# A change to a kernel

A Trainium2 kernel in raw Bass. Each change is traced through the code before it is run; then its result is given, and at the end why.

## The inputs

From the reference program:

~~~python
D_MODEL = 1024
BATCH = 1
SEQ = 256
DEPTH = 2
DEC_BATCH = 8
DEC_SEQ = 16
PAST_LEN = 256
CHUNK = 64
N_A = DEPTH // 2
N_B = DEPTH - N_A
GMLP_BLOCK = 128
D_GATE = 2 * D_MODEL
N_SG = 8
SG_W = D_GATE // N_SG
N_HEADS = 8
NOPE_DIM = 64
ROPE_DIM = 32
V_DIM = 64
Q_RANK = 384
KV_RANK = 256
ROPE_THETA = 10000.0
Q_BLOCK = 128
SCALE = (NOPE_DIM + ROPE_DIM) ** -0.5
N_EGROUPS = 4
EXPERTS_PER_GROUP = 4
N_EXPERTS = N_EGROUPS * EXPERTS_PER_GROUP
TOP_K = 2
D_EXPERT = 512
EPS = 1e-6
NEG = -1e30
kernel_name = 'yoco_gmlp_mla_hmoe_stream_step'
~~~

The reference program's inputs, by name, type and shape:

~~~text
x_prompt: float32 [1, 256, 1024]
x_sample: float32 [8, 16, 1024]
cache_ckv: float32 [8, 256, 256]
cache_krope: float32 [8, 256, 32]
norm_mix: float32 [2, 1024]
norm_ffn: float32 [2, 1024]
gm_w_in: float32 [1, 1024, 4096]
gm_b_in: float32 [1, 4096]
gm_ln_g: float32 [1, 2048]
gm_ln_b: float32 [1, 2048]
gm_w_s: float32 [1, 8, 128, 128]
gm_b_s: float32 [1, 8, 128]
gm_w_out: float32 [1, 2048, 1024]
gm_b_out: float32 [1, 1024]
kv_norm: float32 [1024]
w_dkv: float32 [1024, 288]
kv_a_norm: float32 [256]
k_rope_norm: float32 [32]
w_uk: float32 [256, 8, 64]
w_uv: float32 [256, 8, 64]
k_nope_norm: float32 [64]
w_dq: float32 [1, 1024, 384]
q_a_norm: float32 [1, 384]
w_uq: float32 [1, 384, 8, 96]
q_nope_norm: float32 [1, 64]
q_rope_norm: float32 [1, 32]
w_o: float32 [1, 512, 1024]
moe_w_group: float32 [2, 1024, 4]
moe_b_group: float32 [2, 4]
moe_w_expert: float32 [2, 1024, 16]
moe_b_expert: float32 [2, 16]
moe_w1: float32 [2, 16, 1024, 512]
moe_w3: float32 [2, 16, 1024, 512]
moe_w2: float32 [2, 16, 512, 1024]
~~~

## The kernel

This version passes the check below. Parts that the changes do not touch are left out, as marked.

~~~python
from contextlib import ExitStack
import numpy as np
import concourse.bass as bass
from concourse import mybir
ALU = mybir.AluOpType
ACT = mybir.ActivationFunctionType
AX = mybir.AxisListType
F32 = mybir.dt.float32
F32R = mybir.dt.float32r
I32 = mybir.dt.int32
U32 = mybir.dt.uint32
P = 128
TILES = 3
SAMPLE = 2
TOK = TILES * P
D = 1024
KD = D // P
# ... lines 18 to 21 left out
SEQ, DECB, DECS, PAST = 256, 8, 16, 256
CHUNK = 64
HEADS, NOPE, ROPE, VD = 8, 64, 32, 64
QK = NOPE + ROPE
QR, KVR = 384, 256
SCALE = QK ** -0.5
NG, EPG = 4, 4
NE = NG * EPG
DE = 512
KE = DE // P
EPS = 1e-6
BIG = 1e30
NEG = -1e30
SLOTS = 2 * TOK
# ... lines 36 to 41 stand in the diff
V_STORED, LAT_STORED = 16, 16 + 96
M_MOE = [N_IN + N_OUT, N_IN + N_OUT + 3 * NE]
C_ID, C_UP, C_ONE = 0, 128, 256
# ... lines 45 to 49 left out
C_OWN = C_HEADS + 224
C_EPS = C_OWN + 240
C_SLOT = C_EPS + 1
CONST_W = C_SLOT + CAP
# ... lines 54 to 75 left out
def build(nc, A, O):
    top = ExitStack()
    with top:
        def sem(name):
            return top.enter_context(nc.semaphore(name))
        def sb(name, shape, dt=F32, scope=top):
            return scope.enter_context(nc.sbuf_tensor(name, shape, dt))
        xrows = nc.dram_tensor("moe_xrows", (ROWS, D), F32, kind="Internal").ap()
        yrows = nc.dram_tensor("moe_yrows", (ROWS, D), F32, kind="Internal").ap()
        h = sb("h", [P, TILES, D])
        const = sb("const", [P, CONST_W])
        ident, upper, ones = const[:, C_ID:C_ID + P], const[:, C_UP:C_UP + P], const[:, C_ONE:C_ONE + P]
        with ExitStack() as before:
            raw = sb("raw", [P, 3, WCOL], F32, before)
# ... lines 90 to 95 left out
        ps = top.enter_context(nc.psum_tensor("ps", [P, 8, 512], F32))
        raw_loaded = [sem(f"raw_loaded{i}") for i in range(6)]
        wh_ready, wl_ready, w_used = sem("wh_ready"), sem("wl_ready"), sem("w_used")
        dve_step, act_step = sem("dve_step"), sem("act_step")
        steps = {"dve": 0, "act": 0}
        def dve_link(v, ins):
            steps["dve"] += 1
            ins.then_inc(dve_step, 1)
            v.wait_ge(dve_step, steps["dve"])
# ... lines 105 to 117 left out
        def root(a, x):
            roots["ms_a"] += 1
            a.wait_ge(ms_ready, roots["ms_a"])
            nc.scalar.activation(x, x, ACT.Sqrt).then_inc(rms_ready, 1)
# ... lines 122 to 168 left out
        ln_c, squares = ln_rows[:, 0:2], ln_rows[:, 2]
# ... lines 170 to 198 left out
        def gm_sync(sp):
# ... lines 200 to 207 left out
            for m in range(1, N_IN + N_OUT):
# ... lines 209 to 211 left out
                dst = raw_in(m % 2) if m < N_IN else raw_out(m % 2)
# ... lines 213 to 552 left out
        moe = ExitStack()
# ... lines 554 to 564 left out
        with ExitStack() as before:
            spare = sb("moe_spare", [P, 2, D], F32, before)
        xsplit = [[sb(f"moe_x{p}{i}", [P, KD, CAP], F32R, moe) for p in "hl"] for i in range(2)]
        sil = sb("moe_silu", [CAP, DE], F32, moe)
        hid = sb("moe_hidden", [CAP, DE], F32, moe)
        hth, htl = sb("moe_hTh", [P, KE, CAP], F32R, moe), sb("moe_hTl", [P, KE, CAP], F32R, moe)
        rows = sb("moe_rows", [P, 4, D], F32, moe)
# ... lines 572 to 576 left out
        pick = sb("rt_pick", [P, 2, TILES, NE], F32, moe)
        tmp = sb("rt_tmp", [P, TILES, NE], F32, moe)
        best = sb("rt_best", [P, 6, TILES], F32, moe)
        ex = sb("rt_exp", [P, TILES, NG + 1], F32, moe)
        wts = sb("rt_weight", [P, 2, TILES], F32, moe)
        picked = sb("rt_picked", [P, TILES + 1, NE], F32R, moe)
        spot = sb("rt_spot", [P, TILES, NE], F32, moe)
# ... lines 584 to 587 left out
        dst = sb("rt_dst", [P, 2 * TILES], F32, moe)
        dst_i = sb("rt_dst_i", [P, TILES * 2], U32, moe)
        first_i = sb("rt_first_i", [P, NE], I32, moe)
        with ExitStack() as before:
            squares_junk = sb("rt_squares", [P, D], F32, before)
        hot = sb("rt_hot", [P, 2, TILES, CAP], F32, moe)
        ov = sb("rt_over", [P, 4, NE], F32, moe)
        ovb = sb("rt_over_block", [P, EXTRA, NE], F32, moe)
# ... lines 596 to 604 stand in the diff
        rt_exp, rt_picked, rt_rank = sem("rt_expd"), sem("rt_pickd"), sem("rt_rankd")
        rt_hot = sem("rt_hotd")
        rt_dst, rt_table, scattered = sem("rt_dstd"), sem("rt_table"), sem("scattered")
        x_loaded = [sem("x_loaded0"), sem("x_loaded1")]
        xT_done, xh_ready, xl_ready = sem("xT_done"), sem("xh_ready"), sem("xl_ready")
        silu_done, hid_done = sem("silu_done"), sem("hid_done")
# ... lines 611 to 616 stand in the diff
                eng.wait_ge(s, n)
        SLOT = [[2, 3, 4, 5, 0, 1], [0, 3, 4, 5, 1, 2]]
        RAW_BASE = [N_IN // 2 + N_OUT // 2] * 2 + [1] + [0] * 3
        def raw_count(l, slot, q):
# ... lines 621 to 626 left out
        def moe_sync(sp, l):
            m0, E0, S = M_MOE[l], NE * l, SLOT[l]
            def load(name, e, j, slot):
                if not (isinstance(j, int) and j < 6):
                    sp.wait_ge(w_used, m0 + j - 5)
                sp.dma_start(moe_w_view(w_raw[slot], KE if name == "moe_w2" else KD),
                             w_in_expert(l, name, e)).then_inc(raw_loaded[slot], 16)
            if l == 0:
# ... lines 635 to 640 left out
                sp.wait_ge(w_used, m0 - 1)
                load("moe_w2", 0, 4, S[4])
                sp.wait_ge(w_used, m0)
# ... lines 644 to 668 left out
            n_over = sp.value_load(ovt_i[0:1, 2 * EXTRA:2 * EXTRA + 1], min_val=0, max_val=EXTRA)
            sp.sem_inc(s["st"], 16)
            with sp.Fori(0, EXTRA) as i:
# ... lines 672 to 679 stand in the diff
                        sp.dma_start(moe_w_view(raw[:, slot, :], KE if slot == 2 else KD),
# ... lines 681 to 697 stand in the diff
        def is_last(e):
            return isinstance(e, int) and e == NE - 1
# ... lines 700 to 717 stand in the diff
                g.dma_start(rows[0:CAP, par, :], xrows[bass.ds(row, CAP), :]).then_inc(x_loaded[par], 16)
            for e in range(2, 4):
                load_x(e, e % 2)
# ... lines 721 to 731 stand in the diff
            t_ = tmp[:, :, 0:n]
            w = const[:, C_RANKW:C_RANKW + n].unsqueeze(1).to_broadcast(shape)
            dve_link(v, nc.vector.tensor_reduce(value, x, AX.X, ALU.max))
            dve_link(v, nc.vector.tensor_tensor(t_, x, value.unsqueeze(2).to_broadcast(shape), ALU.is_equal))
# ... lines 736 to 738 left out
        def by_slice(x, n):
            return x.rearrange("q (p k) -> q k p", k=n)
# ... lines 741 to 746 left out
        def route_vector(v, l):
# ... lines 748 to 780 left out
            shape = [P, TILES, NE]
# ... lines 782 to 799 left out
        def expert_hot(v, e):
            shape = [P, TILES, CAP]
# ... lines 802 to 882 left out
        def moe_split_h(a, l, j, hi, r, q):
            slot = SLOT[l][r]
            a.wait_ge(raw_loaded[slot], 16 * raw_count(l, slot, q))
            if isinstance(j, int) and j < 3:
                a.wait_ge(w_used, M_MOE[l] - (1 if l == 0 and j == 0 else 0))
            else:
                a.wait_ge(w_used, M_MOE[l] + j - 2)
            nc.scalar.activation(w_hi[hi][:], w_raw[slot], ACT.Copy).then_inc(wh_ready, 1)
        def moe_split_l(v, l, j, hi, r):
# ... lines 892 to 899 stand in the diff
            E0 = NE * l
            def x_high(e, par):
                a.wait_ge(xT_done, E0 + e + 1)
                nc.scalar.activation(x_part(xsplit[par][0]), x_banks(), ACT.Copy).then_inc(xh_ready, 1)
            def hidden_high(e):
                a.wait_ge(hT_done, E0 + e + 1)
                nc.scalar.activation(hth[:], ps[:, BH, 0:KE * CAP].rearrange("p (k t) -> p k t", t=CAP), ACT.Copy
                                     ).then_inc(hh_ready, 1)
            def y_copy(e, par):
# ... lines 909 to 920 stand in the diff
            def step(e, par, m):
                a.wait_ge(w_used, M_MOE[l] + (1 if is_first(e) else 3 * e))
                at_least(a, hid_done, E0 + e)
                nc.scalar.activation(sil[:], ps[0:CAP, BA], ACT.Silu).then_inc(silu_done, 1)
                if not is_first(e):
                    hidden_high(e - 1)
# ... lines 927 to 933 stand in the diff
                    moe_split_h(a, l, 4, 1, 4, 0)
                else:
                    moe_split_h(a, l, 3 * e + 3, 0, 0 if par else 3, m + par)
# ... lines 937 to 959 stand in the diff
        def moe_vector(v, l):
            E0 = NE * l
            def x_low(e, par):
                v.wait_ge(xh_ready, E0 + e + 1)
                nc.vector.tensor_tensor(x_part(xsplit[par][1]), x_banks(), x_part(xsplit[par][0]).bitcast(F32),
                                        ALU.subtract).then_inc(xl_ready, 1)
            def hidden_low(e):
                v.wait_ge(hh_ready, E0 + e + 1)
                nc.vector.tensor_tensor(htl[:], ps[:, BH, 0:KE * CAP].rearrange("p (k t) -> p k t", t=CAP),
                                        hth[:].bitcast(F32), ALU.subtract).then_inc(hl_ready, 1)
# ... lines 970 to 974 left out
            def step(e, par, m):
                if not is_first(e):
                    hidden_low(e - 1)
                moe_split_l(v, l, *([3, 0, 3] if is_first(e) else [3 * e + 2, 2, 5 if par else 2]))
                v.wait_ge(w_used, M_MOE[l] + (2 if is_first(e) else 3 * e + 1))
                v.wait_ge(silu_done, E0 + e + 1)
                nc.vector.tensor_tensor(hid[:].rearrange("q (k p) -> q k p", k=KE), by_slice(sil[:], KE), by_slice(ps[0:CAP, BB], KE),
                                        ALU.mult).then_inc(hid_done, 1)
                if is_last(e):
                    return
                x_low(e + 1, 1 - par)
                if is_first(e):
                    moe_split_l(v, l, 4, 1, 4)
# ... lines 988 to 1008 stand in the diff
            def transpose_x(e, par):
                pe.wait_ge(x_loaded[par], 112 * l + 8 * (e - par))
                at_least(pe, xl_ready, E0 + e)
                for k in range(KD):
                    last = nc.tensor.transpose(ps[:, BX + k // 4, (k % 4) * CAP:(k % 4 + 1) * CAP],
                                               rows[0:CAP, par, k * P:(k + 1) * P], ident[0:CAP, 0:CAP])
                last.then_inc(xT_done, 1)
# ... lines 1016 to 1020 left out
            def transpose_hidden(e):
                pe.wait_ge(hid_done, E0 + e + 1)
# ... lines 1023 to 1027 left out
            def product_y(e, j, hi, r):
                pe.wait_ge(hl_ready, E0 + e + 1)
                at_least(pe, y_out, E0 + e)
                wh, wl = moe_w_view(w_hi[hi][:], KE), moe_w_view(w_lo[SLOT[l][r]], KE)
# ... lines 1032 to 1038 stand in the diff
                        last = nc.tensor.matmul(ps[:, BX + k // 4, (k % 4) * CAP:(k % 4 + 1) * CAP], rows[:, t, k * P:(k + 1) * P],
                                                hot[:, e, t], start=t == 0, stop=t == TILES - 1)
                last.then_inc(xT_done, 1)
            gather_x(0)
            def step(e, par, m):
                f = is_first(e)
                pe.wait_ge(xl_ready, E0 + e + 1)
                at_least(pe, silu_done, E0 + e)
                product_x(e, par, *([0, 0, 0] if f else [3 * e - 1, 2, 2 if par else 5]), BA).then_inc(w_used, 1)
                if not f:
                    transpose_hidden(e - 1)
                at_least(pe, hid_done, E0 + e)
                product_x(e, par, *([1, 1, 1] if f else [3 * e, 0, 3 if par else 0]), BB).then_inc(w_used, 1)
                if f:
                    gather_x(1)
                elif not is_last(e):
# ... lines 1055 to 1063 stand in the diff
            with pe.Fori(0, EXTRA) as i:
                with pe.If(n_over > i):
# ... lines 1066 to 1084 stand in the diff
                    for c in range(2):
                        for k in range(KE):
                            last = nc.tensor.matmul(ps[0:CAP, BY + c], rows[:, 3, k * CAP:(k + 1) * CAP],
                                                    moe_w_view(raw[:, 2], KE)[:, k, c * 512:c * 512 + 512],
# ... lines 1089 to 1095 left out
        w_uk = sb("at_w_uk", [P, 2, HEADS * NOPE], F32, at)
# ... lines 1097 to 1102 left out
        gain2 = sb("at_gain", [P, D], F32, at)
# ... lines 1104 to 1112 left out
        ast = sb("at_stat", [P, 64], F32, at)
# ... lines 1114 to 1132 left out
        w_dkv = raw[:, 0, 0:KD * (KVR + ROPE)].rearrange("p (k n) -> p k n", k=KD)
# ... lines 1134 to 1137 left out
        cT = raw[:, 2, uq_end:uq_end + 512].rearrange("p (a s t) -> p a s t", a=2, s=2)
        sq = raw[:, 2, uq_end + 512:uq_end + 1024]
        w_o = raw[:, 2, :].rearrange("p (k n) -> p k n", k=4)
# ... lines 1141 to 1148 stand in the diff
        sm_s, sm_step, sm_max, sm_exp, sm_rsum, sm_p, sm_pT, sm_pTc, sm_pc, sm_pcc = map(
            sem, ["sm_s", "sm_step", "sm_maxd", "sm_expd", "sm_rsum", "sm_p", "sm_pT", "sm_pTc", "sm_pc", "sm_pcc"])
        sm_o, pads_zeroed = sem("sm_o"), sem("pads_zeroed")
        at_xn, at_xT, at_xc, at_proj, at_projc = map(sem, ["at_xn", "at_xTd", "at_xc", "at_proj", "at_projc"])
# ... lines 1153 to 1157 left out
        at_v, at_kcat, at_KT, at_kT = sem("at_v"), sem("at_kcatd"), sem("at_KT"), sem("at_kTd")
        at_sc, at_p1, at_e, at_p2, at_PTc, at_pv, at_o = map(
# ... lines 1160 to 1165 stand in the diff
                step(2 * i + 1, 1)
                step(2 * i + 2, 0)
            step(n - 1, 1)
        def load_cached(sp, half):
            n = slice(8 * half, 8 * half + 8)
            sp.dma_start(cst[:, n, 0:KVR], A["cache_ckv"].rearrange("b (t p) r -> p (b t) r", p=P)[:, n]
                         ).then_inc(ld_cache[half], 16)
# ... lines 1173 to 1193 stand in the diff
            g.dma_start(g_kr[:], A["k_rope_norm"].rearrange("(a n) -> a n", a=1).partition_broadcast(P)).then_inc(ld_atg, 16)
            g.dma_start(g_qa[:], A["q_a_norm"].partition_broadcast(P)).then_inc(ld_atg, 16)
            g.dma_start(g_qr[:], A["q_rope_norm"].partition_broadcast(P)).then_inc(ld_atg, 16)
# ... lines 1197 to 1212 left out
        def scale_rows(v, x, a, b, st, gain_row=None):
            y = x[:, :, a:b]
            shape = [P, x.shape[1], b - a]
# ... lines 1216 to 1234 left out
        def at_vector(v):
            inverse_rms(v, work[:, 0])
            v.wait_ge(ld_kvg, 32)
            for t in range(TILES):
                if t:
                    v.wait_ge(at_xT, 2 * t)
# ... lines 1241 to 1249 stand in the diff
            v.wait_ge(ld_atg, 96)
            v.wait_ge(at_projc, 2 * TILES)
# ... lines 1252 to 1256 left out
            scale_rows(v, cq_all, 0, QR, ast[:, 6:9], g_qa[:]).then_inc(at_cqn, 1)
            dve_link(v, nc.vector.tensor_tensor(g_qk[0:NOPE, 2:3], g_qk[0:NOPE, 0:1], g_qk[0:NOPE, 1:2], ALU.mult))
            dve_link(v, scale_rows(v, c_all, 0, KVR, ast[:, 0:3], g_kva[:]))
            dve_link(v, scale_rows(v, c_all, KVR, KVR + ROPE, ast[:, 3:6], g_kr[:]))
            cos3 = const[:, C_COS:C_COS + 48].rearrange("p (t c) -> p t c", t=TILES)
# ... lines 1262 to 1267 stand in the diff
                v.wait_ge(at_qc, t + 1)
                j = work[:, 0, 0:HEADS * QK].rearrange("p (h n) -> p h n", h=HEADS)
                dve_link(v, nc.vector.tensor_tensor(j, q_sb[:, t], q_sb[:, t], ALU.mult))
                for a_, b_, c_ in ((0, NOPE, 10), (NOPE, QK, 34)):
                    st = ast[:, c_ + HEADS * t:c_ + HEADS * (t + 1)]
# ... lines 1273 to 1280 left out
            shape = [P, TILES, HEADS, 16]
# ... lines 1282 to 1286 left out
            nc.vector.tensor_scalar(new_rinv[:], ps[:, 7, 0:P], 1.0 / NOPE, EPS, ALU.mult, ALU.add).then_inc(nw_rinv, 1)
            for t in range(2):
                prompt_softmax(v, t)
            def step(b, par):
                v.wait_ge(sm_exp, b + 1)
                nc.vector.reciprocal(sst[:, par, 2:3], sst[:, par, 2:3]).then_inc(sm_rsum, 1)
                v.wait_ge(sm_rsum, b + 1)
                nc.vector.tensor_scalar(s_sb[:, par], s_sb[:, par], sst[:, par, 2:3], None, ALU.mult).then_inc(sm_p, 1)
                if not (isinstance(b, int) and b == DECB - 1):
                    scores(v, b + 1, 1 - par)
# ... lines 1297 to 1310 left out
        def mean_squares(v, half):
            v.wait_ge(ch_ssq, 4 * half + 4)
            nc.vector.tensor_scalar(rinv[:, 4 * half:4 * half + 4, 0:KC], ps[:, 6:8].rearrange("p b (x k) -> p (b x) k", x=2),
                                    1.0 / NOPE, EPS, ALU.mult, ALU.add).then_inc(ch_rms, 1)
        def inverse_key_rms(v, half):
            v.wait_ge(ch_rinv, half + 1)
            x = rinv[:, 4 * half:4 * half + 4, 0:KC]
            dve_link(v, nc.vector.reciprocal(x, x))
        def scores(v, b, par):
# ... lines 1320 to 1328 left out
            own = const[:, bass.ds(C_OWN + P - DECS - DECS * b, P)]
# ... lines 1330 to 1348 left out
        def softmax(v, t, x, shape):
            m, s = rmax[:], rsum[:]
            dve_link(v, nc.vector.tensor_reduce(m, x, AX.X, ALU.max))
            nc.vector.tensor_tensor(x, x, m.unsqueeze(2).to_broadcast(shape), ALU.subtract).then_inc(at_p1, 1)
# ... lines 1353 to 1355 left out
            nc.vector.tensor_tensor(x, x, s.unsqueeze(2).to_broadcast(shape), ALU.mult).then_inc(at_p2, 1)
        at_ps = sem("at_ps")
        def prompt_softmax(v, t):
# ... lines 1359 to 1368 left out
            own = slice(t * P, (t + 1) * P)
# ... lines 1370 to 1379 left out
            v.wait_ge(at_pv, t + 1)
            o3 = ps[:, 6:8].rearrange("p b (h x q) -> p (b h) x q", h=2, x=2)
# ... lines 1382 to 1412 stand in the diff
                        a.wait_ge(at_proj, t)
                    nc.scalar.activation(work[:, 2 + i].rearrange("p (b n) -> p b n", b=2), ps[:, 2 * i:2 * i + 2],
                                         ACT.Copy).then_inc(at_xc, 1)
# ... lines 1416 to 1423 stand in the diff
            for t in range(TILES):
                a.wait_ge(at_cqT, t + 1)
                if t:
                    a.wait_ge(at_qd, t)
                nc.scalar.activation(cqT[:], ps[:, 6, 0:QR].rearrange("p (k t) -> p k t", k=3), ACT.Copy).then_inc(at_cqTc, 1)
# ... lines 1429 to 1434 left out
            nc.scalar.activation(cTn[:].rearrange("p s k -> p (s k)"), ps[:, 6, 0:2 * P], ACT.Copy).then_inc(nw_copy, 1)
            nc.scalar.activation(krT[NOPE:QK, DECB, 0:P], ps[NOPE:QK, 6, 2 * P:3 * P], ACT.Copy).then_inc(nw_copy, 1)
# ... lines 1437 to 1463 left out
            def step(b, par):
                a.wait_ge(sm_max, b + 1)
                nc.scalar.activation(s_sb[:, par], s_sb[:, par], ACT.Exp, bias=sst[:, par, 1:2], scale=SCALE,
                                     accum_out=sst[:, par, 2:3]).then_inc(sm_exp, 1)
                a.wait_ge(sm_pT, b + 1)
                nc.scalar.activation(psT[:, par], ps[:, 4 + par, 0:KALL], ACT.Copy).then_inc(sm_pTc, 1)
                a.wait_ge(sm_pc, b + 1)
                nc.scalar.activation(pcT[:, :, :, bass.ds(b, 1), :].rearrange("p s h a q -> p s h (a q)"),
                                     ps[:, 6 + par, 0:2 * P].rearrange("p (s h q) -> p s h q", s=2, h=HEADS),
                                     ACT.Copy).then_inc(sm_pcc, 1)
# ... lines 1474 to 1478 left out
        def roots_of_keys(a, half):
            a.wait_ge(ch_rms, half + 1)
            x = rinv[:, 4 * half:4 * half + 4, 0:KC]
            nc.scalar.activation(x, x, ACT.Sqrt).then_inc(ch_rinv, 1)
# ... lines 1483 to 1485 left out
        def key_tiles(a):
# ... lines 1487 to 1496 left out
            for n in range(NEW):
# ... lines 1498 to 1500 left out
                nc.scalar.activation(vp[:, n], ps[:, 3], ACT.Copy).then_inc(at_v, 1)
# ... lines 1502 to 1505 left out
                a.wait_ge(at_ms, n + 1)
                nc.scalar.activation(kst[:, n], kst[:, n], ACT.Sqrt).then_inc(at_rt, 1)
# ... lines 1508 to 1522 stand in the diff
                        nc.tensor.transpose(ps[:, 0, s * KC + i * P:s * KC + (i + 1) * P], row[:, s * P:(s + 1) * P], ident)
                    last = nc.tensor.transpose(ps[0:QK, 1, i * P:(i + 1) * P], row[:, KVR - NOPE:], ident)
                last.then_inc(ch_T, 1)
            def sum_squares(b, par):
                pe.wait_ge(ch_sq, 2 * b + 2)
                out = ps[:, 6 + b % 4 // 2, (b % 2) * KC:(b % 2 + 1) * KC]
                for hp in range(4):
                    last = nc.tensor.matmul(out, head_sums(hp), sqT[:, par, hp * KC:(hp + 1) * KC], start=hp == 0, stop=hp == 3)
                last.then_inc(ch_ssq, 1)
# ... lines 1532 to 1543 stand in the diff
                    for s in range(2):
                        last = nc.tensor.matmul(ps[:, 2 + hp // 2, (hp % 2) * KC:(hp % 2 + 1) * KC],
                                                w_uk[:, s, hp * P:(hp + 1) * P],
                                                cTs[:, b, s],
# ... lines 1548 to 1558 stand in the diff
                    pe.wait_ge(at_xn, 2 * t + i + 1)
# ... lines 1560 to 1567 left out
                for i, (w, n) in enumerate(((w_dkv, KVR + ROPE), (w_dq, QR))):
                    for k in range(KD):
# ... lines 1570 to 1579 stand in the diff
            pe.wait_ge(ch_rms, 2)
# ... lines 1581 to 1599 left out
            nc.tensor.transpose(ps[0:QK, 6, 2 * P:3 * P], c_sb[:, SAMPLE, KVR - NOPE:], ident).then_inc(nw_product, 1)
# ... lines 1601 to 1667 left out
            def step(b, par):
                if 0 < b < DECB - 1:
                    sample_scores(b + 1, 1 - par)
                pe.wait_ge(sm_p, b + 1)
                for c in range(3):
                    last = nc.tensor.transpose(ps[:, 4 + par, c * P:(c + 1) * P], s_sb[:, par, c * P:(c + 1) * P], ident)
                last.then_inc(sm_pT, 1)
                if b >= 2:
                    pe.wait_ge(sm_pcc, b - 1)
                pe.wait_ge(sm_pTc, b + 1)
                for s in range(2):
                    for c in range(3):
                        rows_ = c_sb[:, SAMPLE] if c == 2 else cst[:, 2 * b + c]
                        last = nc.tensor.matmul(ps[:, 6 + par, s * P:(s + 1) * P], rows_[:, s * P:(s + 1) * P],
                                                psT[:, par, c * P:(c + 1) * P], start=c == 0, stop=c == 2)
                last.then_inc(sm_pc, 1)
# ... lines 1684 to 1777 left out
def kernel(**inputs):
# ... lines 1779 to 1784 left out
    for name in _INS:
        a = _np.ascontiguousarray(inputs[name])
        arrays[f"in_{name}_dram"] = a
        ins[name] = nc.dram_tensor(f"in_{name}_dram", a.shape, _mybir.dt.from_np(a.dtype), kind="ExternalInput").ap()
    arrays["in_const_dram"] = constants()
    ins["const"] = nc.dram_tensor("in_const_dram", (P, CONST_W), _mybir.dt.float32, kind="ExternalInput").ap()
    for i, (shape, dtype) in enumerate(_OUTS):
# ... lines 1792 to 1796 left out
~~~

## The check

Each version is built for the chip and then run in the instruction-level simulator with its race detector on. The run must end, and the outputs must be finite and agree with the reference within bounds. A version can fail by a data race, a semaphore race, a deadlock, NaN or inf, wrong values, a read of memory that it has not written, or a refusal by the build. The simulator fills memory that was never written with NaN and refuses most reads of bytes that still belong to an earlier tile.

## Change 1, to the kernel above

~~~diff
--- before.py
+++ after.py
@@ -36,6 +36,8 @@
 CAP = 72
 EXTRA = SLOTS // (CAP + 1)
 ROWS = SLOTS + CAP
+KEPT = 2
+SENT = NE - KEPT
 WARM = 40
 WCOL = 4096
 N_IN, N_OUT = 8, 4
@@ -596,9 +598,17 @@
         ovb2 = sb("rt_over_block2", [P, EXTRA, NE], F32, moe)
         ovt = sb("rt_over_table", [P, 2 * EXTRA + 1], F32, moe)
         ovt_i = sb("rt_over_table_i", [P, 2 * EXTRA + 1], I32, moe)
+        kept_hot = sb("rt_kept_hot", [CAP, KEPT, TOK], F32, moe)
+        near = sb("rt_kept_near", [P, TILES, KEPT], F32, moe)
+        kept = sb("rt_kept", [P, 2, TILES, KEPT], F32, moe)
+        kept_w = sb("rt_kept_weight", [P, TILES, KEPT], F32, moe)
+        sent_w = sb("rt_sent_weight", [P, 2, TILES], F32, moe)
+        back_i = sb("rt_back_i", [P, 2 * TILES], U32, moe)
         moe.close()
         xT_rows = [rows[:, 3], spare[:, 0], rows[:, 3]]
-        y_rows = [rows[:, i] for i in range(4)] + [spare[:, i] for i in range(2)]
+        def y_rows(l, i):
+            return raw[:, SLOT[l][0], i * D:(i + 1) * D] if i < 4 else rows[:, i - 4]
+        SPREAD = [(0, 1), (2, 3), (4, 7)]
         BX, BA, BB, BH, BY, BR = 0, 2, 3, 4, 5, 7
         pad_written = sem("pad_written")
         rt_xn, rt_xT, rt_xTc, rt_logits = sem("rt_xn"), sem("rt_xT"), sem("rt_xTc"), sem("rt_logits")
@@ -611,6 +621,7 @@
         hT_done, hh_ready, hl_ready = sem("hT_done"), sem("hh_ready"), sem("hl_ready")
         y_out, y_stored, y_final = sem("y_out"), sem("y_stored"), sem("y_final")
         y_back, combined = [sem(f"y_back{t}") for t in range(TILES)], sem("combined")
+        kept_T, spread = sem("kept_T"), sem("spread")
         over = [{k: sem(f"over{l}_{k}") for k in ("w", "x", "pe", "act", "hid", "st")} for l in range(2)]
         def at_least(eng, s, n):
             if not isinstance(n, int) or n > 0:
@@ -672,8 +683,10 @@
                 with sp.If(n_over > i):
                     e = sp.value_load(ovt_i[0:1, bass.ds(i, 1)], min_val=0, max_val=NE - 1)
                     row = sp.value_load(ovt_i[0:1, bass.ds(i + EXTRA, 1)], min_val=0, max_val=SLOTS)
-                    sp.wait_ge(y_stored, 16 * (E0 + NE))
+                    sp.wait_ge(y_stored, 16 * SENT * (l + 1))
+                    sp.wait_ge(y_out, E0 + NE)
                     sp.wait_ge(w_used, m0 + 3 * NE)
+                    sp.wait_ge(spread, TILES * (l + 1))
                     at_least(sp, s["st"], 16 * i + 16)
                     sp.dma_start(rows[0:CAP, 0, :], xrows[bass.ds(row, CAP), :]).then_inc(s["x"], 16)
                     for slot, name in enumerate(("moe_w1", "moe_w3", "moe_w2")):
@@ -681,17 +694,19 @@
                                      w_in_expert(l, name, e)).then_inc(s["w"], 16)
                     at_least(sp, s["act"], 4 * i + 4)
                     sp.dma_start(yrows[bass.ds(row, CAP), :], rows[0:CAP, 2, :]).then_inc(s["st"], 16)
+            at_least(sp, s["st"], 16 * n_over + 16)
+            sp.wait_ge(y_stored, 16 * SENT * (l + 1))
+            sp.sem_inc(y_final, 1)
             if l == 0:
                 load_cache(sp)
-            at_least(sp, s["st"], 16 * n_over + 16)
-            sp.wait_ge(y_stored, 16 * (E0 + NE))
-            sp.sem_inc(y_final, 1)
-        def experts(eng, step):
-            for e in range(3):
+        def experts(eng, step, after=()):
+            for e in range(5):
                 step(e, e % 2, e // 2)
-            with eng.Fori(0, (NE - 4) // 2) as i:
-                step(2 * i + 3, 1, i + 1)
-                step(2 * i + 4, 0, i + 2)
+                if e >= 2 and e - 2 < len(after):
+                    after[e - 2]()
+            with eng.Fori(0, (NE - 6) // 2) as i:
+                step(2 * i + 5, 1, i + 2)
+                step(2 * i + 6, 0, i + 3)
             step(NE - 1, 1, NE // 2 - 1)
         def is_first(e):
             return isinstance(e, int) and e == 0
@@ -700,18 +715,21 @@
         def moe_pool(g, l):
             if l == 0:
                 g.dma_start(xrows[SLOTS:ROWS], A["x_prompt"][0, 0:CAP, :]).then_inc(pad_written, 16)
+                for r in range(0, ROWS, SEQ):
+                    n = min(SEQ, ROWS - r)
+                    g.dma_start(yrows[r:r + n], A["x_prompt"][0, 0:n, :]).then_inc(pad_written, 16)
                 g.wait_ge(gm_xn, 2 * TILES)
             g.dma_start(gain[:], A["norm_ffn"][l:l + 1, :].partition_broadcast(P)).then_inc(ld_gain, 16)
             if l == 0:
                 g.wait_ge(rt_xn, TILES)
                 g.dma_start(gain[:], A["kv_norm"].rearrange("(a n) -> a n", a=1).partition_broadcast(P)).then_inc(ld_kvg, 16)
-            g.wait_ge(rt_dst, l + 1)
+            g.wait_ge(pad_written, 16 * (1 + -(-ROWS // SEQ)))
+            g.wait_ge(rt_dst, 2 * l + 1)
             for t in range(TILES):
                 for k in range(2):
                     g.indirect_dma_start(xrows[0:SLOTS], bass.IndirectOffsetOnAxis(ap=dst_i[:, TILES * k + t:TILES * k + t + 1], axis=0),
                                          rows[:, t], None).then_inc(scattered, 16)
             g.wait_ge(scattered, 16 * 2 * TILES * (l + 1))
-            g.wait_ge(pad_written, 16)
             def load_x(e, par):
                 row = g.value_load(first_i[0:1, bass.ds(e, 1)], min_val=0, max_val=SLOTS)
                 g.wait_ge(xT_done, NE * l + (2 if isinstance(e, int) and e == 2 else e - 1))
@@ -721,11 +739,14 @@
             with g.Fori(0, NE // 2 - 2) as i:
                 load_x(2 * i + 4, 0)
                 load_x(2 * i + 5, 1)
+            g.wait_ge(rt_dst, 2 * l + 2)
             g.wait_ge(y_final, l + 1)
+            g.wait_ge(w_used, M_MOE[l] + 3 * NE - 5)
+            g.wait_ge(xT_done, NE * (l + 1))
             for t in range(TILES):
                 for k in range(2):
-                    g.indirect_dma_start(y_rows[2 * t + k], None, yrows[0:SLOTS],
-                                         bass.IndirectOffsetOnAxis(ap=dst_i[:, TILES * k + t:TILES * k + t + 1], axis=0)
+                    g.indirect_dma_start(y_rows(l, 2 * t + k), None, yrows[0:SLOTS + 1],
+                                         bass.IndirectOffsetOnAxis(ap=back_i[:, TILES * k + t:TILES * k + t + 1], axis=0)
                                          ).then_inc(y_back[t], 16)
         def first_max(v, x, n, out, value, key):
             shape = [P, TILES, n]
@@ -892,8 +913,8 @@
             slot = SLOT[l][r]
             v.wait_ge(wh_ready, M_MOE[l] + j + 2)
             nc.vector.tensor_tensor(w_lo[slot], w_raw[slot], w_hi[hi][:].bitcast(F32), ALU.subtract).then_inc(wl_ready, 1)
-        def x_banks():
-            return ps[:, BX:BX + 2, 0:4 * CAP].rearrange("p b (k t) -> p b k t", t=CAP)
+        def x_banks(bank=BX):
+            return ps[:, bank:bank + 2, 0:4 * CAP].rearrange("p b (k t) -> p b k t", t=CAP)
         def x_part(x):
             return x[:].rearrange("p (b k) t -> p b k t", b=2)
         def moe_scalar(a, l):
@@ -909,12 +930,12 @@
                 a.wait_ge(w_used, M_MOE[l] + (3 * NE if is_last(e) else 3 * e + 5))
                 if is_first(e):
                     a.wait_ge(scattered, 16 * 2 * TILES * (l + 1))
-                at_least(a, y_stored, 16 * (E0 + e - 1))
+                at_least(a, y_stored, 16 * (SENT * l + e - 1))
                 nc.scalar.activation(rows[0:CAP, 2 + par].rearrange("p (b n) -> p b n", b=2), ps[0:CAP, BY:BY + 2],
                                      ACT.Copy).then_inc(y_out, 1)
             def store_y(e, par):
                 row = a.value_load(first_i[0:1, bass.ds(e, 1)], min_val=0, max_val=SLOTS)
-                at_least(a, y_stored, 16 * (E0 + e))
+                at_least(a, y_stored, 16 * (SENT * l + e))
                 a.wait_ge(y_out, E0 + e + 1)
                 a.dma_start(yrows[bass.ds(row, CAP), :], rows[0:CAP, 2 + par, :]).then_inc(y_stored, 16)
             x_high(0, 0)
@@ -927,7 +948,6 @@
                 moe_split_h(a, l, *([3, 0, 3, 0] if is_first(e) else [3 * e + 2, 2, 5 if par else 2, m]))
                 if is_last(e):
                     y_copy(e - 1, 1 - par)
-                    store_y(e - 1, 1 - par)
                     return
                 x_high(e + 1, 1 - par)
                 if is_first(e):
@@ -937,23 +957,22 @@
                     y_copy(e - 1, 1 - par)
                     moe_split_h(a, l, 3 * e + 4, 1, 1 if par else 4, m + par)
                     store_y(e - 1, 1 - par)
-            a.wait_ge(rt_dst, l + 1)
+            a.wait_ge(rt_dst, 2 * l + 1)
             experts(a, step)
             hidden_high(NE - 1)
             y_copy(NE - 1, 1)
-            store_y(NE - 1, 1)
             a.wait_ge(rt_table, l + 1)
             n_over = a.value_load(ovt_i[0:1, 2 * EXTRA:2 * EXTRA + 1], min_val=0, max_val=EXTRA)
             s = over[l]
             with a.Fori(0, EXTRA) as i:
                 with a.If(n_over > i):
                     a.wait_ge(s["pe"], 4 * i + 1)
-                    nc.scalar.activation(rows[:, 1, 0:KD * CAP].rearrange("p (b k t) -> p b k t", b=2, t=CAP), x_banks(),
+                    nc.scalar.activation(rows[:, 1, 0:KD * CAP].rearrange("p (b k t) -> p b k t", b=2, t=CAP), x_banks(BY),
                                          ACT.Copy).then_inc(s["act"], 1)
                     a.wait_ge(s["pe"], 4 * i + 2)
-                    nc.scalar.activation(sil[:], ps[0:CAP, BA], ACT.Silu).then_inc(s["act"], 1)
+                    nc.scalar.activation(sil[:], ps[0:CAP, BY], ACT.Silu).then_inc(s["act"], 1)
                     a.wait_ge(s["pe"], 4 * i + 3)
-                    nc.scalar.activation(rows[:, 3, 0:KE * CAP], ps[:, BH, 0:KE * CAP], ACT.Copy).then_inc(s["act"], 1)
+                    nc.scalar.activation(rows[:, 3, 0:KE * CAP], ps[:, BY, 0:KE * CAP], ACT.Copy).then_inc(s["act"], 1)
                     a.wait_ge(s["pe"], 4 * i + 4)
                     nc.scalar.activation(rows[0:CAP, 2].rearrange("p (b n) -> p b n", b=2), ps[0:CAP, BY:BY + 2],
                                          ACT.Copy).then_inc(s["act"], 1)
@@ -988,21 +1007,55 @@
                 else:
                     moe_split_l(v, l, 3 * e + 3, 0, 0 if par else 3)
                     moe_split_l(v, l, 3 * e + 4, 1, 1 if par else 4)
-            experts(v, step)
+            def keep_rows():
+                v.wait_ge(xT_done, E0 + KEPT)
+                own = spot[:, :, SENT:NE]
+                for i in range(KEPT):
+                    shape = [P, TILES, CAP]
+                    dve_link(v, nc.vector.tensor_tensor(hot[:, i], const[:, C_SLOT:C_SLOT + CAP].unsqueeze(1).to_broadcast(shape),
+                                                        own[:, :, i].unsqueeze(2).to_broadcast(shape), ALU.is_equal))
+                dve_link(v, nc.vector.tensor_scalar(near[:], own, float(CAP), None, ALU.is_le))
+                for k in range(2):
+                    dve_link(v, nc.vector.tensor_tensor(kept[:, k], pick[:, k, :, SENT:NE], near[:], ALU.mult))
+                within = best[:, 0:2]
+                dve_link(v, nc.vector.tensor_reduce(within, kept[:], AX.X, ALU.add))
+                for k in range(2):
+                    dve_link(v, nc.vector.tensor_tensor(kept[:, k], kept[:, k], wts[:, k].unsqueeze(2).to_broadcast([P, TILES, KEPT]),
+                                                        ALU.mult))
+                dve_link(v, nc.vector.tensor_tensor(kept_w[:], kept[:, 0], kept[:, 1], ALU.add))
+                for i in range(KEPT):
+                    shape = [P, TILES, CAP]
+                    last = nc.vector.tensor_tensor(hot[:, i], hot[:, i], kept_w[:, :, i].unsqueeze(2).to_broadcast(shape), ALU.mult)
+                    last.then_inc(rt_hot, 1)
+                dve_link(v, nc.vector.tensor_reduce(sent_w[:], kept[:], AX.X, ALU.add))
+                dve_link(v, nc.vector.tensor_tensor(sent_w[:], wts[:], sent_w[:], ALU.subtract))
+                d3 = dst[:].rearrange("p (k t) -> p k t", k=2)
+                dve_link(v, nc.vector.scalar_tensor_tensor(within, d3, -float(SLOTS), within, ALU.add, ALU.mult))
+                dve_link(v, nc.vector.tensor_tensor(d3, d3, within, ALU.subtract))
+                nc.vector.tensor_copy(back_i[:], dst[:]).then_inc(rt_dst, 1)
+            def kept_columns(i):
+                v.wait_ge(kept_T, KEPT * l + i + 1)
+                nc.vector.tensor_copy(kept_hot[:, i], ps[0:CAP, BR, 0:TOK]).then_inc(rt_hot, 1)
+            experts(v, step, [keep_rows, lambda: kept_columns(0), lambda: kept_columns(1)])
             hidden_low(NE - 1)
             n_over = v.value_load(ovt_i[0:1, 2 * EXTRA:2 * EXTRA + 1], min_val=0, max_val=EXTRA)
             s = over[l]
             with v.Fori(0, EXTRA) as i:
                 with v.If(n_over > i):
                     v.wait_ge(s["act"], 4 * i + 2)
-                    nc.vector.tensor_tensor(hid[:].rearrange("q (k p) -> q k p", k=KE), by_slice(sil[:], KE), by_slice(ps[0:CAP, BB], KE),
-                                            ALU.mult).then_inc(s["hid"], 1)
+                    nc.vector.tensor_tensor(hid[:].rearrange("q (k p) -> q k p", k=KE), by_slice(sil[:], KE),
+                                            by_slice(ps[0:CAP, BY + 1], KE), ALU.mult).then_inc(s["hid"], 1)
             for t in range(TILES):
                 v.wait_ge(y_back[t], 32 * (l + 1))
-                dve_link(v, nc.vector.scalar_tensor_tensor(h[:, t], y_rows[2 * t], wts[:, 0, t:t + 1], h[:, t],
+                dve_link(v, nc.vector.scalar_tensor_tensor(h[:, t], y_rows(l, 2 * t), sent_w[:, 0, t:t + 1], h[:, t],
                                                            ALU.mult, ALU.add))
-                nc.vector.scalar_tensor_tensor(h[:, t], y_rows[2 * t + 1], wts[:, 1, t:t + 1], h[:, t],
-                                               ALU.mult, ALU.add).then_inc(combined, 1)
+                dve_link(v, nc.vector.scalar_tensor_tensor(h[:, t], y_rows(l, 2 * t + 1), sent_w[:, 1, t:t + 1], h[:, t],
+                                                           ALU.mult, ALU.add))
+            for t in range(TILES):
+                b0, b1 = SPREAD[t]
+                v.wait_ge(spread, TILES * l + t + 1)
+                nc.vector.tensor_tensor(h[:, t].rearrange("p (c n) -> p c n", c=2), h[:, t].rearrange("p (c n) -> p c n", c=2),
+                                        ps[:, b0:b1 + 1:b1 - b0], ALU.add).then_inc(combined, 1)
             v.wait_ge(combined, TILES * (l + 1))
         def moe_tensor(pe, l):
             E0, m0 = NE * l, M_MOE[l]
@@ -1032,7 +1085,7 @@
                 split_product(pe, m0 + j, [[ps[0:CAP, BY], ps[0:CAP, BY + 1]]], lambda t, k: hth[:, k],
                               lambda t, k: htl[:, k], wh, wl, KE, 2).then_inc(w_used, 1)
             def gather_x(e):
-                pe.wait_ge(rt_hot, 2 * l + e + 1)
+                pe.wait_ge(rt_hot, 3 * KEPT * l + e + 1)
                 at_least(pe, xl_ready, E0 + e)
                 for k in range(KD):
                     for t in range(TILES):
@@ -1055,9 +1108,27 @@
                     transpose_x(e + 1, 1 - par)
                 if not f:
                     product_y(e - 1, 3 * e + 1, 1, 4 if par else 1)
-            experts(pe, step)
+            def turn_kept(i):
+                pe.wait_ge(rt_hot, 3 * KEPT * l + 2 * KEPT + i)
+                for t in range(TILES):
+                    last = nc.tensor.transpose(ps[0:CAP, BR, t * P:(t + 1) * P], hot[:, i, t], ident)
+                last.then_inc(kept_T, 1)
+            def spread_y(i, t):
+                for c in range(2):
+                    last = nc.tensor.matmul(ps[:, SPREAD[t][c]], kept_hot[:, i, t * P:(t + 1) * P],
+                                            rows[0:CAP, 2 + i, c * 512:c * 512 + 512], start=i == 0, stop=i == KEPT - 1)
+                return last
+            experts(pe, step, [lambda: turn_kept(0), lambda: turn_kept(1)])
             transpose_hidden(NE - 1)
+            pe.wait_ge(rt_hot, 3 * KEPT * (l + 1))
+            pe.wait_ge(y_out, E0 + NE - 1)
+            spread_y(0, 0)
+            spread_y(0, 1)
             product_y(NE - 1, 3 * NE - 1, 2, 5)
+            spread_y(0, 2)
+            pe.wait_ge(y_out, E0 + NE)
+            for t in range(TILES):
+                spread_y(1, t).then_inc(spread, 1)
             pe.wait_ge(rt_table, l + 1)
             n_over = pe.value_load(ovt_i[0:1, 2 * EXTRA:2 * EXTRA + 1], min_val=0, max_val=EXTRA)
             s = over[l]
@@ -1066,19 +1137,19 @@
                     pe.wait_ge(s["x"], 16 * i + 16)
                     pe.wait_ge(s["st"], 16 * i + 16)
                     for k in range(KD):
-                        last = nc.tensor.transpose(ps[:, BX + k // 4, (k % 4) * CAP:(k % 4 + 1) * CAP],
+                        last = nc.tensor.transpose(ps[:, BY + k // 4, (k % 4) * CAP:(k % 4 + 1) * CAP],
                                                    rows[0:CAP, 0, k * P:(k + 1) * P], ident[0:CAP, 0:CAP])
                     last.then_inc(s["pe"], 1)
                     pe.wait_ge(s["act"], 4 * i + 1)
                     pe.wait_ge(s["w"], 48 * i + 48)
-                    for bank, slot in ((BA, 0), (BB, 1)):
+                    for bank, slot in ((BY, 0), (BY + 1, 1)):
                         for k in range(KD):
                             last = nc.tensor.matmul(ps[0:CAP, bank], rows[:, 1, k * CAP:(k + 1) * CAP],
                                                     moe_w_view(raw[:, slot], KD)[:, k], start=k == 0, stop=k == KD - 1)
                     last.then_inc(s["pe"], 1)
                     pe.wait_ge(s["hid"], i + 1)
                     for k in range(KE):
-                        last = nc.tensor.transpose(ps[:, BH, k * CAP:(k + 1) * CAP], hid[:, k * P:(k + 1) * P],
+                        last = nc.tensor.transpose(ps[:, BY, k * CAP:(k + 1) * CAP], hid[:, k * P:(k + 1) * P],
                                                    ident[0:CAP, 0:CAP])
                     last.then_inc(s["pe"], 1)
                     pe.wait_ge(s["act"], 4 * i + 3)
@@ -1141,8 +1212,8 @@
         ld_at, ld_atg, ld_kvg, ld_wo = sem("ld_at"), sem("ld_atg"), sem("ld_kvg"), sem("ld_wo")
         ld_at2 = sem("ld_at2")
         ld_cache = [sem("ld_cache0"), sem("ld_cache1")]
-        uk_T, uk_Tc, ch_T, ch_c, ch_K, ch_sq, ch_ssq, ch_rms, ch_rinv = map(
-            sem, ["uk_T", "uk_Tc", "ch_T", "ch_cd", "ch_K", "ch_sqd", "ch_ssq", "ch_rmsd", "ch_rinvd"])
+        ch_T, ch_c, ch_K, ch_sq, ch_ssq, ch_rms, ch_rinv = map(
+            sem, ["ch_T", "ch_cd", "ch_K", "ch_sqd", "ch_ssq", "ch_rmsd", "ch_rinvd"])
         nw_product, nw_copy, nw_ssq, nw_rinv, sq_ready = map(
             sem, ["nw_product", "nw_copy", "nw_ssq", "nw_rinvd", "sq_readyd"])
         qa_done, qa_copied = sem("qa_done"), sem("qa_copied")
@@ -1160,6 +1231,7 @@
             sem, ["at_sc", "at_p1", "at_e", "at_p2", "at_PTc", "at_pv", "at_o"])
         at_y = sem("at_y")
         NEW = 2
+        LEADS, ENDS = (0, 2, 4), (2, 4, DECB)
         def pairs_of(eng, step, n):
             step(0, 0)
             with eng.Fori(0, n // 2 - 1) as i:
@@ -1173,21 +1245,22 @@
             sp.dma_start(cst[:, n, KVR:], A["cache_krope"].rearrange("b (t p) r -> p (b t) r", p=P)[:, n]
                          ).then_inc(ld_cache[half], 16)
         def load_cache(sp):
+            sp.wait_ge(w_used, M_MOE[0] + 3 * NE - 2)
+            sp.dma_start(w_uk[:], A["w_uk"].rearrange("(k p) h n -> p k (h n)", p=P)).then_inc(ld_cache[0], 16)
             sp.wait_ge(w_used, M_MOE[0] + 3 * NE - 1)
             load_cached(sp, 0)
+            sp.dma_start(w_dkv, A["w_dkv"].rearrange("(k p) n -> p k n", p=P)).then_inc(ld_at, 16)
             sp.wait_ge(w_used, M_MOE[0] + 3 * NE)
-            sp.dma_start(w_uk[:], A["w_uk"].rearrange("(k p) h n -> p k (h n)", p=P)).then_inc(ld_cache[0], 16)
-        def at_sync(sp):
-            for t in range(TILES):
-                sp.wait_ge(y_back[t], 32)
-            sp.dma_start(w_dkv, A["w_dkv"].rearrange("(k p) n -> p k n", p=P)).then_inc(ld_at, 16)
             sp.dma_start(w_dq, A["w_dq"][0].rearrange("(k p) n -> p k n", p=P)).then_inc(ld_at, 16)
             load_cached(sp, 1)
+        def at_sync(sp):
+            sp.wait_ge(combined, TILES)
             sp.dma_start(w_uq, A["w_uq"][0].rearrange("(k p) h n -> p k (h n)", p=P)).then_inc(ld_at2, 16)
             sp.dma_start(w_uv, A["w_uv"].rearrange("(k p) h n -> p k (h n)", p=P)).then_inc(ld_at2, 16)
             sp.wait_ge(at_qn, 1)
             sp.dma_start(w_o, A["w_o"][0].rearrange("(k p) n -> p k n", p=P)).then_inc(ld_wo, 16)
         def at_pool(g):
+            g.wait_ge(w_used, M_MOE[0] + 3 * NE)
             g.dma_start(gain2[:], A["norm_mix"][1:2, :].partition_broadcast(P)).then_inc(ld_kvg, 16)
             g.wait_ge(combined, TILES)
             g.dma_start(g_kva[:], A["kv_a_norm"].rearrange("(a n) -> a n", a=1).partition_broadcast(P)).then_inc(ld_atg, 16)
@@ -1241,9 +1314,6 @@
                 norm_rows(t, work[:, 0]).then_inc(at_xn, 1)
                 nc.vector.scalar_tensor_tensor(work[:, 1], h[:, t], stat[:, 1, t:t + 1], gain2[:], ALU.mult, ALU.mult
                                                ).then_inc(at_xn, 1)
-                if t == 0:
-                    mean_squares(v, 0)
-            inverse_key_rms(v, 0)
             nc.vector.memset(krT[0:NOPE], 0.0).then_inc(pads_zeroed, 1)
             nc.vector.memset(wukT[NOPE:QK], 0.0).then_inc(pads_zeroed, 1)
             dve_link(v, nc.vector.memset(g_qk[NOPE:QK, :], 1.0))
@@ -1262,6 +1332,8 @@
             sin3 = const[:, C_SIN:C_SIN + 48].rearrange("p (t c) -> p t c", t=TILES)
             rotate(v, c_sb[:, :, KVR:], kr[:], cos3, sin3, [P, TILES, 16])
             nc.vector.tensor_copy(c_sb[:, SAMPLE, KVR:], kr[:, SAMPLE]).then_inc(at_lat, 1)
+            mean_squares(v, 0)
+            inverse_key_rms(v, 0)
             mean_squares(v, 1)
             inverse_key_rms(v, 1)
             for t in range(TILES):
@@ -1382,31 +1454,31 @@
             nc.vector.tensor_copy(oT[0:VD, :, t * P:(t + 1) * P], o3[0:VD, :, 0]).then_inc(at_o, 1)
             nc.vector.tensor_copy(oT[VD:P, :, t * P:(t + 1) * P], o3[VD:P, :, 1]).then_inc(at_o, 1)
         def at_scalar(a):
-            a.wait_ge(uk_T, 1)
+            a.wait_ge(ch_T, 1)
             nc.scalar.activation(wukT[0:NOPE].rearrange("p h n -> p (h n)"),
-                                 ps[0:NOPE, 0:4].rearrange("p b n -> p (b n)"), ACT.Copy).then_inc(uk_Tc, 1)
+                                 ps[0:NOPE, 0:4].rearrange("p b n -> p (b n)"), ACT.Copy).then_inc(ch_c, 1)
             def cache_copies(b):
-                a.wait_ge(ch_T, b + 1)
+                a.wait_ge(ch_T, b + 2)
                 nc.scalar.activation(cTs[:, bass.ds(b, 1)].rearrange("p a s k -> p (a s k)"), ps[:, 0], ACT.Copy
                                      ).then_inc(ch_c, 1)
                 nc.scalar.activation(krT[NOPE:QK, bass.ds(b, 1)].rearrange("p a k -> p (a k)"), ps[NOPE:QK, 1, 0:KC],
                                      ACT.Copy).then_inc(ch_c, 1)
             def squares(b):
-                if b % 4 == 0:
+                if b and b in LEADS:
                     cache_copies(b)
-                if b % 4 < 3:
+                if b and b + 1 not in ENDS:
                     cache_copies(b + 1)
                 for i in range(2):
                     a.wait_ge(ch_K, 2 * b + i + 1)
                     if i == 0 and b >= 2:
                         a.wait_ge(ch_ssq, b - 1)
                     nc.scalar.activation(sqT[:, b % 2, i * 512:i * 512 + 512], ps[:, 2 + i], ACT.Square).then_inc(ch_sq, 1)
-            for b in range(4):
-                squares(b)
+            cache_copies(0)
+            cache_copies(1)
             root(a, stat[:, 1, 0:TILES])
-            for t in range(TILES):
-                if t == 1:
-                    roots_of_keys(a, 0)
+            squares(0)
+            squares(1)
+            for t in range(TILES):
                 for i in range(2):
                     a.wait_ge(at_xT, 2 * t + i + 1)
                     if t:
@@ -1416,8 +1488,11 @@
                 a.wait_ge(at_proj, t + 1)
                 nc.scalar.activation(c_sb[:, t], ps[:, 4, 0:KVR + ROPE], ACT.Copy).then_inc(at_projc, 1)
                 nc.scalar.activation(cq_sb[:, t], ps[:, 5, 0:QR], ACT.Copy).then_inc(at_projc, 1)
+            squares(2)
+            root(a, ast[:, 0:9])
+            squares(3)
             squares(4)
-            root(a, ast[:, 0:9])
+            roots_of_keys(a, 0)
             for b in range(5, DECB):
                 squares(b)
             roots_of_keys(a, 1)
@@ -1508,15 +1583,16 @@
             kT_copy(NEW - 1)
         def at_tensor(pe):
             pe.wait_ge(ld_cache[0], 48)
+            pe.wait_ge(combined, 2)
             for s in range(2):
                 for hh in range(HEADS):
                     last = nc.tensor.transpose(ps[0:NOPE, hh // 2, (hh % 2) * KVR + s * P:(hh % 2) * KVR + (s + 1) * P],
                                                w_uk[:, s, hh * NOPE:(hh + 1) * NOPE], ident)
-            last.then_inc(uk_T, 1)
-            pe.wait_ge(uk_Tc, 1)
+            last.then_inc(ch_T, 1)
+            pe.wait_ge(ch_c, 1)
             def turn_cache(b):
                 if b:
-                    pe.wait_ge(ch_c, 2 * b)
+                    pe.wait_ge(ch_c, 2 * b + 1)
                 for i in range(2):
                     row = cst[:, 2 * b + i]
                     for s in range(2):
@@ -1532,12 +1608,11 @@
             def head_sums(hp):
                 return const[:, C_HEADS + 96 - 32 * hp:C_HEADS + 96 - 32 * hp + P]
             def prepare(b, par):
-                if b % 4 == 0:
-                    pe.wait_ge(ld_cache[b // 4], 48 - 16 * (b // 4))
+                if b in LEADS:
                     turn_cache(b)
-                if b % 4 < 3:
+                if b + 1 not in ENDS:
                     turn_cache(b + 1)
-                pe.wait_ge(ch_c, 2 * b + 1)
+                pe.wait_ge(ch_c, 2 * b + 2)
                 for hp in range(4):
                     if hp % 2 == 0 and b:
                         pe.wait_ge(ch_sq, 2 * b + hp // 2 - 1)
@@ -1548,11 +1623,13 @@
                                                 start=s == 0, stop=s == 1)
                     if hp % 2:
                         last.then_inc(ch_K, 1)
-                if b % 4:
+                if b not in LEADS:
                     sum_squares(b - 1, 1 - par)
-            for b in range(4):
+                if b + 1 in ENDS:
+                    sum_squares(b, par)
+            pe.wait_ge(combined, TILES)
+            for b in range(2):
                 prepare(b, b % 2)
-            sum_squares(3, 1)
             pe.wait_ge(ld_at, 32)
             for t in range(TILES):
                 for i in range(2):
@@ -1570,10 +1647,12 @@
                         last = nc.tensor.matmul(ps[:, 4 + i, 0:n], work[:, 2 + i, k * P:(k + 1) * P], w[:, k],
                                                 start=k == 0, stop=k == KD - 1)
                 last.then_inc(at_proj, 1)
+            for b in range(2, 4):
+                prepare(b, b % 2)
+            pe.wait_ge(ld_cache[1], 32)
             pe.wait_ge(ch_rms, 1)
             for b in range(4, DECB):
                 prepare(b, b % 2)
-            sum_squares(DECB - 1, 1)
             pe.wait_ge(ld_at2, 32)
             pe.wait_ge(at_cqn, 1)
             pe.wait_ge(at_projc, 2 * TILES)
~~~

### Trace

1. The diff by hunk.
- KEPT=2, SENT=14.
- New moe buffers: `kept_hot`, `near`, `kept`, `kept_w`, `sent_w`, `back_i` (about 3.2 KB per partition). `y_rows` moves to a raw slot plus rows 0 and 1. SPREAD names the banks.
- Semaphores `kept_T` and `spread` are added; `uk_T` and `uk_Tc` go.
- Sync: overflow waits change, and `load_cache` moves after `y_final`. `experts` runs five static trips plus `after` hooks.
- Pool: yrows prefill, rt_dst 2l+1 and 2l+2, return gather through `back_i`.
- Scalar: `y_stored` counts by SENT, two stores go, overflow uses BY.
- Vector: `keep_rows`, `kept_columns`, new combine.
- PE: `turn_kept`, `spread_y`, overflow banks.
- Attention: cache preparation reordered over LEADS/ENDS, loads moved, `ch_T`/`ch_c` shifted by one.

2. `experts`: static e=0..4, then five Fori trips give e=5,6 through 13,14, then 15. For e=5, m=i+2=2=5//2; for e=6, m=3. The hooks run after e=2,3,4 on Vector and after e=2,3 on PE.

3. Does `rt_hot` add up? Per layer: two from the first expert hots, two from `keep_rows`, two from `kept_columns`, so 6 = 3*KEPT. `gather_x(e)` waits 6l+e+1. `turn_kept(0)` waits 6l+4, both scaled hots. `turn_kept(1)` waits 6l+5, the first column copy, so bank 7 is free to overwrite. The final wait is 6(l+1). All increments come from Vector.

4. Can the hooks deadlock? `keep_rows` waits `xT_done` E0+2, reached in PE step 0. Vector step 2 needs PE step 2 products (w_used through 8), `transpose_hidden(1)` and `transpose_x(3)`, all before `turn_kept(0)`. `kept_columns(0)` follows Vector step 3 and needs kept_T 1, issued after PE step 2. `turn_kept(1)` follows PE step 3 and needs that copy. `kept_columns(1)` needs kept_T 2. The chain has no cycle.

5. Vector arithmetic in `keep_rows`. Each dependent operation sits behind `dve_link`, which matters because the Trainium skill says the Vector drain does not make a same-engine read after write safe. The last hot multiplies increment `rt_hot` without a link, but the next operations read `kept` and `wts`. `within` is best[:,0:2], [P,2,TILES], matching the reduce of kept [P,2,TILES,KEPT]. dst becomes dst-(dst-768)*within: 768 when kept, unchanged otherwise. `sent_w` is wts-wts=0 exactly for kept picks. The definitions of spot and C_SLOT, which decide `is_le` CAP, are left out.

6. Does row 768 hold finite data? The prefill covers 0, 256, 512 and 768 with 256, 256, 256 and 72 rows, four DMAs; pad_written reaches 16*5, and 1+ceil(840/256)=5. Pool waits for this before scattering; the first `y_copy` waits `scattered`, so every store follows the prefill. The gather is over yrows[0:769], so index 768 is in bounds.

7. Stores. Steps 1..14 store experts 0..13: fourteen. `y_copy(14)` waits 13 stores, so row buffer 2 (last stored for 12) is free. `y_copy(15)` waits 14, freeing buffer 3. `y_final` waits 16*14*(l+1). Experts 14 and 15 therefore remain in rows 2 and 3.

8. Spread banks before PE writes them. Banks 0,1: PE step 15 waited xl_ready E0+16. Banks 2,3: `transpose_hidden(15)` waits hid_done E0+16. Bank 4: `product_y(15)` waits hl_ready before `spread_y(0, 2)`. Bank 7: rt_hot 6(l+1). rows 2 is written by `y_copy(14)`, waited by y_out E0+15; its own wait, w_used 47, is met by product_y(14) inside PE step 15. Each accumulation group owns a bank, so start on one does not clear another's bits. The slice 4:8:3 gives banks 4 and 7; the single PSUM input of the add is legal on Vector.

9. Overflow. It starts after `spread`, so rows 2 and 3 may be reused, and after y_out E0+16, so BY is free. Only banks 5,6 are written: transposes, ACT copy (act 4i+1), two products, Silu then Vector multiply of bank 6, hidden transpose after `hid`, copy, product after act 4i+3. The next trip waits `st`, which follows the copy of the result. Banks 0-4 and 7 keep the spread sums.

10. Return gather targets. For l=0, raw slot 2 is r=0, last used by j=42 (e=14, second product), count m0+43=3NE-5: exactly the wait. For l=1 it is slot 0, also r=0. rows 0 and 1 wait xT_done NE(l+1); overflow use of both is closed by `y_final`.

11. Early attention loads. w_dkv goes to raw slot 0 (r=4, j=46, count 47=3NE-1). w_dq follows 3NE, the r=5 count; its exact place is left out. All stand behind the `st` wait, so overflow weights are finished with. Raw slot 2 stays with the gathered rows until w_uq, which waits `combined` 3. Do w_uk and cst overlay live MoE buffers? Their waits 46, 47 and 48 are the last uses of w_hi[0], [1], [2]; the exact offsets are left out, so this cannot be settled further.

12. Combine against attention. All `y_rows` and `sent_w` reads come in the first loop, so combined 2 already follows them, as well as banks 0-3. PE transposes w_uk into banks 0-3 after combined 2, and `wukT` is written after that; tile 2 still reads only h and banks 4,7. PE then waits combined 3 before any other bank.

13. Cache order. ch_c is 1 after wukT, then two per b: `turn_cache(b)` waits 2b+1, `prepare` 2b+2; ch_T is b+2. ACT copies 0,1 before squares 0,1; 2,3 inside squares(2); 4,5 inside squares(4); 6 and 7 in 5 and 6. PE turns in the same order. sum_squares is issued for 0,1 in prepare(1), 2,3 in prepare(3), then 4 through 7.

14. A cycle among ACT, PE and Vector? PE prepare(4) waits ch_rms 1. Vector reaches mean_squares(0) after root(ast), which ACT runs after squares(2), fed by PE prepare(2) after the projections. ACT squares(4) then waits prepare(4), and roots_of_keys(0) comes after it; Vector waits there only after having issued ch_rms 1. Nothing circular. Banks 6,7 hold the sums until mean_squares; sum_squares(1) waits ch_sq 4 before x transposes reuse banks 0-3. ld_cache[0]=48, [1]=32 and ld_at=32 match their DMAs.

15. No fault is established. The riskiest new access is `spread_y` into banks the expert loop was reading, closed by the xl_ready, hid_done, hl_ready and rt_hot waits. The residual risk is overlay or space in unprinted allocations and the slot numbering. The forecast is a pass.

Verdict before the run: it passes the check (chance of passing: 75 in 100).

### Result

The version passed the check. It also gave the right result on a Trainium2 chip.

## Why change 1 passed

A near version failed with a data race:

~~~text
RaceCondition: Single-core race (core 0)
WRITE(at_gain) without proper synchronization with prior op READ(moe_wl5) which is PE instruction #2469, but this WRITE is only synchronized with PE instructions through #2419. The current op is SDMA packets on SWDGE queue 0 (qPoolDynamic) engines 0,1,2,3,4,5,6,7,8,9,10,11,12,13,14,15 (#57 on engine 0).
Prior Instruction I-5170 :  PE Matmult out=[dt.float32@ps_set+1536:[[4096, 72], [1, 512]]] in=[dt.float32r@moe_wl5_set+2560:[[4096, 128], [1, 512]], dt.float32r@moe_xh1_set+360:[[576, 128], [1, 72]]] start_tensor_calc=False stop_tensor_calc=False tile_size=(128, 128) tile_position=(0, 0) 
[cut]
~~~

From that version to this one:

~~~diff
--- before.py
+++ after.py
@@ -716,5 +716,7 @@
             if l == 0:
                 g.dma_start(xrows[SLOTS:ROWS], A["x_prompt"][0, 0:CAP, :]).then_inc(pad_written, 16)
-                g.dma_start(yrows[SLOTS:ROWS], A["x_prompt"][0, 0:CAP, :]).then_inc(pad_written, 16)
+                for r in range(0, ROWS, SEQ):
+                    n = min(SEQ, ROWS - r)
+                    g.dma_start(yrows[r:r + n], A["x_prompt"][0, 0:n, :]).then_inc(pad_written, 16)
                 g.wait_ge(gm_xn, 2 * TILES)
             g.dma_start(gain[:], A["norm_ffn"][l:l + 1, :].partition_broadcast(P)).then_inc(ld_gain, 16)
@@ -722,5 +724,5 @@
                 g.wait_ge(rt_xn, TILES)
                 g.dma_start(gain[:], A["kv_norm"].rearrange("(a n) -> a n", a=1).partition_broadcast(P)).then_inc(ld_kvg, 16)
-            g.wait_ge(pad_written, 32)
+            g.wait_ge(pad_written, 16 * (1 + -(-ROWS // SEQ)))
             g.wait_ge(rt_dst, 2 * l + 1)
             for t in range(TILES):
@@ -1259,4 +1261,5 @@
             sp.dma_start(w_o, A["w_o"][0].rearrange("(k p) n -> p k n", p=P)).then_inc(ld_wo, 16)
         def at_pool(g):
+            g.wait_ge(w_used, M_MOE[0] + 3 * NE)
             g.dma_start(gain2[:], A["norm_mix"][1:2, :].partition_broadcast(P)).then_inc(ld_kvg, 16)
             g.wait_ge(combined, TILES)
@@ -1489,6 +1492,7 @@
             root(a, ast[:, 0:9])
             squares(3)
+            squares(4)
             roots_of_keys(a, 0)
-            for b in range(4, DECB):
+            for b in range(5, DECB):
                 squares(b)
             roots_of_keys(a, 1)
~~~

The place most easily broken is the load into `gain2` (`at_gain`), whose bytes overlap `moe_wl5`, as the message shows. Before the change Pool was ordered behind the experts by `y_final`, which followed `sp.wait_ge(y_stored, 16 * (E0 + NE))`: all 16 stores of layer 0, the last after `y_copy(15)`, which waits for w_used `M_MOE[0] + 3 * NE`.

Now only SENT = 14 stores exist, and expert 13's is the last; its `y_copy(13)` waits for 44 of the 48 products. Pool's own wait before the return gather, `M_MOE[l] + 3 * NE - 5`, covers 43. In the near version nothing beyond product 44 held `gain2` back.

The message names a PE Matmult reading `moe_wl5` and `moe_xh1` into `ps_set+1536`, which is bank 3, BB. For l=0, slot 5 is r=3, so this is `product_x` of an odd expert. Expert 13's is product 40, already waited for; expert 15's is product 46, beyond 44.

The line `g.wait_ge(w_used, M_MOE[0] + 3 * NE)`, in front of the DMA in `at_pool`, covers all 48. The rule, from the message, is that a write over bytes another engine reads must be synchronised with that read. The simulator and the chip run both passed.

The trace in hindsight. The forecast was right. Steps 7, 10 and 11 supplied the numbers that matter: 14 stores, w_used 43 at the return gather, later waits at 46, 47 and 48. Yet step 1 does not list the new wait in `at_pool`, and no step follows `gain2` after `y_final` was weakened, so the near version's fault was never tested. Step 15 put the main risk on `spread_y`. Step 3 relies on left-out lines for the first two `rt_hot` increments, step 5 for `spot`, and step 11 for the offsets of `w_uk`, `cst` and `w_dq`. The pass settles those doubts for the tested inputs.

To carry over. When a change removes the last stores behind a completion semaphore, list every later write that was ordered only through that semaphore, and check that each has its own wait for the last reader of the overlaid bytes.
